# Two-layer encoder: spatial gating or attention, memory attention, gated feed-forward

A Trainium2 kernel in Tile, and a series of changes to it. Each change is traced through the code, then its result is given.

Each of two layers runs a mixing part (spatial gating in layer 0, rotary self-attention in layer 1, memory attention in both), an output projection and a gated feed-forward part. TensorE multiplies F32R operands split into `hi` and `lo` as three products, accumulating in PSUM tiles of tags "acc" and "m"; ScalarE and VectorE do the splits, exponentials and copies and, with GpSimd for the inverse roots, the norms. A Python clock ticks twice per four-chunk weight unit, eight times per `linear`, and `later` queues work by tick and then by queueing order, which interleaves attention, turns and memory loads with the matmuls when the code is traced. The traces below count clocks and ticks from the start of layer 1. Most intermediates are 2 KiB tiles of tag "a" from a pool of 36 in the mix parts, and turns go through TensorE into a `misc` tile (four slots in the mix parts) or through a DMA transpose. Tile derives all waits from the traced reads and writes, and a slot returns when the last access of its tile is done.

## The inputs

The reference program's inputs, by name, type and shape:

~~~text
x: float32 [1, 256, 2048]
mem: float32 [1, 256, 2048]
g_mix: float32 [2, 2048]
g_ffn: float32 [2, 2048]
w_in_a: float32 [1, 2048, 3584]
g_v_a: float32 [1, 1536]
w_spatial: float32 [1, 12, 128, 128]
b_spatial: float32 [1, 12, 128]
w_in_b: float32 [1, 2048, 3072]
g_q_b: float32 [1, 128]
g_k_b: float32 [1, 128]
g_mem: float32 [2, 2048]
w_mem_kv: float32 [2, 2048, 1024]
g_mq: float32 [2, 128]
g_mk: float32 [2, 128]
w_out: float32 [2, 2048, 2048]
w_gate_up: float32 [2, 2048, 11264]
w_down: float32 [2, 5632, 2048]
~~~

## The kernel

This version passes the check below.

~~~python
from contextlib import ExitStack
import numpy as np
import concourse.bass as bass
import concourse.tile as tile
from concourse import mybir
from concourse.masks import make_identity
from concourse._compat import with_exitstack
F32 = mybir.dt.float32
F32R = mybir.dt.float32r
U16 = mybir.dt.uint16
AF = mybir.ActivationFunctionType
ALU = mybir.AluOpType
AX = mybir.AxisListType
P = 128
D = 2048
S = 256
DEPTH = 2
HD = 128
TOK = 1536
MEMW = 512
DFF = 5632
GRID_W = 64
ROPE_THETA = 10000.0
EPS = 1e-6
NB = 512
NT = S // P
KD = D // P
KC2 = 2
KC4 = 4
MIX_TILES = 36
FFN_TILES = 26
W_TILES = 3
RAW_TILES = 4
KC3 = 3
COLUMNS = ("mix", "ffn", "mem")
class Parts:
    def __init__(self):
        self.ap, self.whole = {}, {}
    def put(self, kc, t, hi, lo):
        self.ap[kc, t] = (hi, lo)
    def get(self, kc, t):
        return self.ap[kc, t]
@with_exitstack
def encoder(ctx: ExitStack, tc: tile.TileContext, x, x_t, mem, mem_t, columns, w_in_a, g_v_a, spatial_t, w_in_b,
            g_q_b, g_k_b, w_mem_kv, g_mq, g_mk, w_out, w_gate_up, w_down, rope_c, rope_s, out):
    nc = tc.nc
    PS = bass.MemoryType.PSUM
    const = ctx.enter_context(tc.tile_pool(name="const", bufs=1))
    xp = ctx.enter_context(tc.tile_pool(name="xp", bufs=1))
    hp = ctx.enter_context(tc.tile_pool(name="hp", bufs=16))
    wp = ctx.enter_context(tc.tile_pool(name="wp", bufs=W_TILES))
    kp = ctx.enter_context(tc.tile_pool(name="kp", bufs=2))
    sp = ctx.enter_context(tc.tile_pool(name="sp", bufs=4))
    psa = ctx.enter_context(tc.tile_pool(name="psa", bufs=4, space=PS))
    room = {}
    uid = [0]
    def nm(s):
        uid[0] += 1
        return f"{s}_{uid[0]}"
    def big(dt=F32, shape=None):
        return room["p"].tile(shape or [P, NB], dt, tag="a", name=nm("a"))
    def small(n, long=False):
        return sp.tile([P, n], F32, tag=f"{'r' if long else 's'}{n}", name=nm(f"s{n}"), bufs=8 if long else 6)
    def open_rooms(scope, name, tiles, banks):
        room["p"] = scope.enter_context(tc.tile_pool(name=name, bufs=tiles, reuse_waits="tile"))
        room["m"] = scope.enter_context(tc.tile_pool(name=f"ps_{name}", bufs=4 // banks, space=PS))
        room["banks"] = banks
    def banks2():
        return room["m"].tile([P, 2, NB], F32, tag="m", name=nm("m"))
    def misc():
        if room["banks"] == 2:
            return banks2()[:, 0]
        return room["m"].tile([P, NB], F32, tag="m", name=nm("m"))
    def v4(a):
        return a.rearrange("p (c n) -> p c n", n=P)
    def bcast4(col):
        return col.unsqueeze(2).to_broadcast([P, 4, P])
    junk = kp.tile([P, 2 * P], F32, name="junk", bufs=1)
    clock = [0]
    queue = []
    def later(delay, fn):
        queue.append((clock[0] + delay, len(queue), fn))
    def tick():
        clock[0] += 1
        run_due(clock[0])
    def run_due(until):
        while True:
            due = sorted(q for q in queue if q is not None and q[0] <= until)
            if not due:
                return
            queue[due[0][1]] = None
            due[0][2]()
    def flush():
        run_due(1 << 30)
    ident = const.tile([P, P], F32, name="ident")
    make_identity(nc, ident)
    mhalf = const.tile([P, 8], F32, name="mhalf")
    nc.gpsimd.memset(mhalf, -0.5)
    X2 = [[xp.tile([P, 2, NB], F32, name=f"x_{t}_{i}") for i in range(2)] for t in range(NT)]
    X = [[X2[t][j // 2][:, j % 2] for j in range(4)] for t in range(NT)]
    def load_x(t, j):
        nc.sync.dma_start(X[t][j], x[0, t * P:(t + 1) * P, j * NB:(j + 1) * NB])
    cols = const.tile([P, len(COLUMNS) * 32 + 12], F32, name="cols")
    bcol = cols[:, len(COLUMNS) * 32:]
    def gslice(kind, l):
        at = 32 * COLUMNS.index(kind) + 16 * l
        return cols[:, at:at + 16]
    ghead, rope_t = {}, {}
    def held(tile, behind):
        nc.gpsimd.tensor_scalar(tile, behind, 1.0, 0.0, ALU.mult, ALU.add)
    def load_tables(l, behind=None):
        names = [(f"mq{l}", g_mq[l], True), (f"mk{l}", g_mk[l], False)]
        if l:
            names += [("q", g_q_b[0], True), ("k", g_k_b[0], False)]
            r = big()
            for i, (key, src) in enumerate((("c", rope_c), ("s", rope_s))):
                rope_t[key] = v4(r)[:, NT * i:NT * i + NT]
                nc.gpsimd.dma_start(rope_t[key], src.rearrange("(t p) d -> p t d", p=P))
        t = big()
        for i, (key, src, query) in enumerate(names):
            ghead[key] = t[:, i * P:(i + 1) * P]
            if behind is not None:
                held(ghead[key][:, :1], behind)
            nc.gpsimd.dma_start(ghead[key], src.partition_broadcast(P))
            if query:
                nc.gpsimd.tensor_scalar(ghead[key], ghead[key], HD ** -0.5, 0.0, ALU.mult, ALU.add)
    def rsqrt_mean(ss, n, width, r=None):
        m = small(n)
        nc.gpsimd.tensor_scalar(m, ss, 1.0 / width, EPS, ALU.mult, ALU.add)
        if r is None:
            r = small(n, long=True)
        nc.gpsimd.tensor_tensor(r, m, mhalf[:, :n], ALU.pow)
        return r
    def split(src, shape):
        hi = big(F32R, shape)
        lo = big(F32R, shape)
        nc.scalar.copy(hi, src)
        nc.vector.tensor_tensor(lo, src, hi.bitcast(F32), ALU.subtract)
        return hi, lo
    def matmul3(out, a, b, start, stop):
        nc.tensor.matmul(out, lhsT=a[0], rhs=b[0], start=start, stop=False)
        nc.tensor.matmul(out, lhsT=a[1], rhs=b[0], start=False, stop=False)
        nc.tensor.matmul(out, lhsT=a[0], rhs=b[1], start=False, stop=stop)
    def transpose4(src, dst):
        for c in range(4):
            nc.tensor.transpose(dst[:, c * P:(c + 1) * P], src[:, c * P:(c + 1) * P], ident)
    def turned(src, ticks, then, over=False, copy=nc.scalar.copy):
        a, b = big(F32, [P, 4, P]), big(F32, [P, 4, P])
        planes, back = [i.bitcast(U16).rearrange("p c n -> p (c n)") for i in (a, b)]
        copy(planes.rearrange("p (h n) -> p h n", h=2), src.bitcast(U16).rearrange("p (n h) -> p h n", h=2))
        nc.scalar.dma_start_transpose(back.rearrange("p (c n) -> p c n", n=P), planes)
        def finish():
            words = src.rearrange("p (c n) -> p c n", c=4) if over else a
            halves = (src.bitcast(U16) if over else planes).rearrange("p (n h) -> p n h", h=2)
            copy(halves, back.rearrange("p (h n) -> p n h", h=2))
            then(words)
        later(ticks, finish)
    def square_sum(src, out):
        for i in range(2):
            nc.scalar.activation(junk, src[:, 2 * P * i:2 * P * (i + 1)], AF.Square, accum_out=out[:, i:i + 1])
    def norm_piece(src, t, j, g, parts, keep):
        tp = misc()
        transpose4(src, tp)
        gained(tp, t, j, g, parts, keep)
        return tp
    def kept(dt, shape):
        return hp.tile(shape, dt, tag="h", name=nm("h"))
    def gained(tp, t, j, g, parts, keep):
        hi = keep(F32R, [P, 4, P])
        lo = keep(F32R, [P, 4, P])
        for c in range(4):
            gc = g[:, 4 * j + c:4 * j + c + 1]
            nc.scalar.activation(hi[:, c, :], v4(tp)[:, c, :], AF.Copy, scale=gc)
            nc.vector.scalar_tensor_tensor(lo[:, c, :], v4(tp)[:, c, :], gc, hi[:, c, :].bitcast(F32), ALU.mult,
                                           ALU.subtract)
            parts.put(4 * j + c, t, hi[:, c, :], lo[:, c, :])
        parts.whole[j, t] = hi, lo
    def gained_pair(src, i, g, parts, keep):
        hi = keep(F32R, [P, 2, S])
        lo = keep(F32R, [P, 2, S])
        for c in range(2):
            gc = g[:, 2 * i + c:2 * i + c + 1]
            nc.scalar.activation(hi[:, c], src[:, c], AF.Copy, scale=gc)
            nc.vector.scalar_tensor_tensor(lo[:, c], src[:, c], gc, hi[:, c].bitcast(F32), ALU.mult, ALU.subtract)
            for t in range(NT):
                ts = slice(t * P, (t + 1) * P)
                parts.put(2 * i + c, t, hi[:, c, ts], lo[:, c, ts])
    class Norm:
        def __init__(self):
            self.ss = [small(8, long=True) for _ in range(NT)]
        def add(self, src, t, j):
            square_sum(src, self.ss[t][:, 2 * j:2 * j + 2])
        def finish(self, out=(None, None)):
            self.r = []
            for t in range(NT):
                tot = small(1)
                nc.vector.tensor_reduce(tot, self.ss[t], AX.X, ALU.add)
                self.r.append(rsqrt_mean(tot, 1, D, out[t]))
    def halves(raw, n, step=KC4):
        hi = wp.tile([P, KC4, NB], F32R, tag="whi", name=nm("whi"))[:, :n]
        lo = wp.tile([P, KC4, NB], F32R, tag="wlo", name=nm("wlo"))[:, :n]
        for c in range(0, n, step):
            cut = slice(c, min(c + step, n))
            nc.scalar.copy(hi[:, cut], raw[:, cut])
            nc.vector.tensor_tensor(lo[:, cut], raw[:, cut], hi[:, cut].bitcast(F32), ALU.subtract)
        return [(hi[:, c, :], lo[:, c, :]) for c in range(n)]
    class Linear:
        def __init__(self, parts, w, n0, nk=KD):
            self.parts, self.w, self.n0, self.left, self.first, self.raw = parts, w, n0, nk, True, {}
            self.acc = [psa.tile([P, NB], F32, tag="acc", name=nm("acc")) for _ in range(NT)]
        def fetch(self, k0, n, cuts=None, engine=nc.sync):
            if k0 not in self.raw:
                self.raw[k0] = wp.tile([P, KC4, NB], F32, tag="raw", name=nm("raw"), bufs=RAW_TILES)
            for c, m in cuts or [(0, n)]:
                src = self.w[(k0 + c) * P:(k0 + c + m) * P, self.n0:self.n0 + NB]
                engine.dma_start(self.raw[k0][:, c:c + m], src.rearrange("(c p) n -> p c n", p=P))
        def run(self, units, step=KC2):
            for k0, n in units:
                if k0 not in self.raw:
                    self.fetch(k0, n)
                raw = self.raw.pop(k0)
                parts = halves(raw[:, :n], n, step)
                for s in range(0, n, KC2):
                    m = min(KC2, n - s)
                    self.left -= m
                    for t in range(NT):
                        for c in range(m):
                            matmul3(self.acc[t], self.parts.get(k0 + s + c, t), parts[s + c],
                                    self.first and c == 0, self.left == 0 and c == m - 1)
                    self.first = False
                    tick()
            return self.acc
    kd = [(k, KC4) for k in range(0, KD, KC4)]
    def linear(parts, w, n0, units=kd, nk=KD):
        return Linear(parts, w, n0, nk).run(units)
    def activation_sums(a0, a1, apart=False):
        if apart:
            q = room["p"].tile([P, KC3, NB], F32, tag="T", name=nm("T"), bufs=2)[:, 0].rearrange("p (c n) -> p c n", n=P)
        else:
            q = big(F32, [P, 4, P])
        nc.vector.tensor_tensor(q[:, 0], a1[:, 0], a1[:, 1], ALU.subtract)
        nc.vector.tensor_tensor(q[:, 2], a1[:, 0], a0[:, 0], ALU.subtract)
        nc.vector.tensor_tensor(q[:, 1], a0[:, 0], q[:, 0], ALU.subtract)
        nc.vector.tensor_tensor(q[:, 3], a0[:, 1], q[:, 1], ALU.subtract)
        if apart:
            hi, lo = [kp.tile([P, 4, P], F32R, tag="sg", name=nm("sg"), bufs=2) for _ in range(2)]
            nc.scalar.copy(hi, q)
            nc.vector.tensor_tensor(lo, q, hi.bitcast(F32), ALU.subtract)
        else:
            hi, lo = split(q, [P, 4, P])
        return [(hi[:, i, :], lo[:, i, :]) for i in range(4)]
    class Columns(list):
        def __init__(self, whole):
            self.whole = whole
            super().__init__(whole[:, n] for n in range(2))
    class Pair:
        def __init__(self, parts, sums, w, na, nb, order, fast, into=None, onto=None):
            self.parts, self.sums, self.w, self.na, self.nb = parts, sums, w, na, nb
            self.into, self.onto = into, onto
            self.bank, self.two, self.part, self.ready = {}, {}, {}, {}
            self.order, self.fast = order, fast
            some = [i for i in order if i in fast]
            many = len(order) - len(some)
            self.of = {1: len(some), 5: len(some), 6: len(some), 7: len(some), 8: 2 * many}
            self.most = len(some) + 2 * many
            self.inmost = some[-1] if some else None
            self.out = into
        def run(self, follow=None):
            for n, i in enumerate(self.order):
                self.prepare(i)
                if n + 1 < len(self.order):
                    self.prepare(self.order[n + 1])
                elif follow:
                    follow.prepare(follow.order[0])
                (self.seven if i in self.fast else self.eight)(i, *self.ready.pop(i))
                if i == self.inmost:
                    self.inner()
        def prepare(self, i):
            if i in self.ready:
                return
            raw = self.fetch(i)
            self.ready[i] = (raw,)
            if i in self.fast:
                T = room["p"].tile([P, KC3, NB], F32, tag="T", name=nm("T"), bufs=2)
                w01 = raw[:, 0].unsqueeze(1).to_broadcast([P, 2, NB])
                nc.vector.tensor_tensor(T[:, :2], raw[:, 1:4:2], w01, ALU.add)
                nc.vector.tensor_tensor(raw[:, 0], T[:, 0], raw[:, 3], ALU.add)
                nc.vector.tensor_tensor(T[:, 2], raw[:, 0], raw[:, 2], ALU.add)
                self.ready[i] = raw, T
        def fetch(self, i):
            raw = wp.tile([P, KC4, NB], F32, tag="raw", name=nm("raw"), bufs=RAW_TILES)
            rows = slice(2 * i * P, (2 * i + 2) * P)
            for cut, n0 in ((slice(1, 3), self.na), (slice(0, 4, 3), self.nb)):
                nc.sync.dma_start(raw[:, cut], self.w[rows, n0:n0 + NB].rearrange("(c p) n -> p c n", p=P))
            return raw
        def add(self, name, a, b):
            if name not in self.bank:
                if name in (1, 5, 6, 7):
                    both = (1, 6) if name in (1, 6) else (5, 7)
                    self.two[both] = banks2()
                    self.bank.update({one: self.two[both][:, i] for i, one in enumerate(both)})
                else:
                    self.bank[name] = psa.tile([P, NB], F32, tag="acc", name=nm("acc"))
            self.part.setdefault(name, 0)
            self.part[name] += 1
            matmul3(self.bank[name], a, b, self.part[name] == 1, self.part[name] == self.of.get(name, self.most))
        def seven(self, i, raw, T):
            t2, w00, w10, w11 = halves(raw, KC4)
            t1, t3, t4 = halves(T, KC3)
            get, (q5, s2, q7, q3) = self.parts.get, self.sums[i]
            k0, k1 = 2 * i, 2 * i + 1
            inner = [(1, get(k0, 0), w00), (6, s2, t2), (5, q5, t1), (7, q7, t3)]
            outer = [(2, get(k1, 0), w10), (3, q3, w11), (4, get(k1, 1), t4)]
            if self.bank:
                inner, outer = inner[:2] + outer[:2], inner[2:] + outer[2:]
            for some in (inner, outer):
                for name, a, b in some:
                    self.add(name, a, b)
                tick()
        def eight(self, i, raw):
            done = i == self.order[-1]
            w01, w00, w10, w11 = halves(raw, 4)
            get, k0, k1 = self.parts.get, 2 * i, 2 * i + 1
            for t, names in ((0, (2, 3)), (1, (4, 8))):
                for name, pair in zip(names, ((w00, w10), (w01, w11))):
                    self.add(name, get(k0, t), pair[0])
                    self.add(name, get(k1, t), pair[1])
                if done:
                    self.outer(t)
                tick()
        def inner(self):
            b = self.bank
            E = room["p"].tile([P, 4, NB], F32, tag="e", name=nm("e"), bufs=1)
            nc.scalar.copy(E[:, 0], b[1])
            nc.vector.tensor_tensor(E[:, 3], b[6], E[:, 0], ALU.subtract)
            nc.vector.tensor_tensor(E[:, 1:3], self.two[5, 7], E[:, 3:].to_broadcast([P, 2, NB]), ALU.add)
            nc.vector.tensor_tensor(E[:, 3], b[5], E[:, 2], ALU.add)
            if self.into:
                for t in range(NT):
                    later(1 + t, lambda t=t: self.add_inner(E, t))
            self.whole = E
            self.out = self.into or [[E[:, 2 * t + n] for n in range(2)] for t in range(NT)]
        def add_inner(self, E, t):
            o = self.into[t]
            if t:
                nc.vector.tensor_tensor(o[0], o[0], E[:, 2], ALU.subtract)
                nc.vector.tensor_tensor(o[1], o[1], E[:, 3], ALU.add)
            else:
                nc.vector.tensor_tensor(o.whole, o.whole, E[:, :2], ALU.add)
        def outer(self, t):
            o = self.out
            for n, name in enumerate(((2, 3), (4, 8))[t]):
                op = ALU.subtract if name == 4 and not self.into else ALU.add
                nc.vector.tensor_tensor(o[t][n], self.bank[name], o[t][n], op)
            if self.onto:
                nc.gpsimd.dma_start(self.onto[t], self.whole[:, 2 * t:2 * t + 2], accum_op=ALU.add)
    def head_norm(acc, r, gain, rope=False):
        ss = small(8)
        for t in range(NT):
            for h in range(4):
                hs = slice(h * P, (h + 1) * P)
                nc.scalar.activation(junk[:, :P], acc[t][:, hs], AF.Square, scale=r[t],
                                     accum_out=ss[:, 4 * t + h:4 * t + h + 1])
        rh = rsqrt_mean(ss, 8, HD)
        res = []
        for t in range(NT):
            rr = small(4)
            nc.vector.tensor_scalar(rr, rh[:, 4 * t:4 * t + 4], r[t], None, ALU.mult)
            qn = big()
            for h in range(4):
                hs = slice(h * P, (h + 1) * P)
                nc.vector.scalar_tensor_tensor(qn[:, hs], acc[t][:, hs], rr[:, h:h + 1], gain, ALU.mult, ALU.mult)
            if rope:
                q5 = qn.rearrange("p (n a h e) -> p n a h e", a=2, h=2, e=32)
                t1 = big()
                nc.vector.tensor_tensor(v4(t1), v4(qn), rope_t["c"][:, t, :].unsqueeze(1).to_broadcast([P, 4, P]), ALU.mult)
                t2 = big()
                t25 = t2.rearrange("p (n a h e) -> p n a h e", a=2, h=2, e=32)
                rs4 = rope_t["s"][:, t, :].rearrange("p (a h e) -> p a h e", h=2, e=32)
                for h in range(2):
                    nc.vector.tensor_tensor(t25[:, :, :, h, :], q5[:, :, :, 1 - h, :],
                                            rs4[:, :, h, :].unsqueeze(1).to_broadcast([P, 4, 2, 32]), ALU.mult)
                nc.vector.tensor_tensor(t1, t1, t2, ALU.add)
                qn = t1
            res.append(qn)
        return res
    def heads_T(qn, dma=False):
        hi = [big(F32R, [P, 2, S]) for _ in range(2)]
        lo = [big(F32R, [P, 2, S]) for _ in range(2)]
        def halves_of(t, whole):
            ts = slice(t * P, (t + 1) * P)
            for pr in range(2):
                src = whole[:, 2 * pr:2 * pr + 2, :]
                nc.scalar.copy(hi[pr][:, :, ts], src)
                nc.vector.tensor_tensor(lo[pr][:, :, ts], src, hi[pr][:, :, ts].bitcast(F32), ALU.subtract)
        for t in range(NT):
            if dma:
                turned(qn[t], 3, lambda whole, t=t: halves_of(t, whole), True, nc.vector.tensor_copy)
            else:
                tp = misc()
                transpose4(qn[t], tp)
                halves_of(t, v4(tp))
        return hi, lo
    def attend(qn, waits, keys, values, kv_of, kc0, parts, dma=None, dma_heads=False):
        st = {}
        def head(p, h):
            return p[0][h // 2][:, h % 2, :], p[1][h // 2][:, h % 2, :]
        def queries():
            st["qT"] = heads_T(qn, dma_heads)
        def scores(pr):
            for h in (2 * pr, 2 * pr + 1):
                kp_ = head(keys(), kv_of(h))
                qp_ = head(st["qT"], h)
                sc = misc()
                for t in range(NT):
                    ts = slice(t * P, (t + 1) * P)
                    matmul3(sc[:, t * S:(t + 1) * S], (qp_[0][:, ts], qp_[1][:, ts]), kp_, True, True)
                nmx = small(2)
                nc.vector.tensor_reduce(nmx, sc.rearrange("p (t k) -> p t k", t=NT), AX.X, ALU.max, negate=True)
                pe = big()
                sm = small(2)
                for t in range(NT):
                    nc.scalar.activation(pe[:, t * S:(t + 1) * S], sc[:, t * S:(t + 1) * S], AF.Exp,
                                         bias=nmx[:, t:t + 1], accum_out=sm[:, t:t + 1])
                rcp = small(2)
                nc.vector.reciprocal(rcp, sm)
                for t in range(NT):
                    nc.vector.tensor_scalar(pe[:, t * S:(t + 1) * S], pe[:, t * S:(t + 1) * S], rcp[:, t:t + 1], None,
                                            ALU.mult)
                st["p", h] = pe
        def turn(pr):
            for h in (2 * pr, 2 * pr + 1):
                pn = st["p", h]
                if dma:
                    def halves_of(whole, h=h):
                        hi, lo = split(whole.rearrange("p (t k) n -> p k t n", t=NT), [P, 2, NT, P])
                        st["t", h] = [a.rearrange("p k t n -> p (k t n)") for a in (hi, lo)]
                    turned(pn, 3, halves_of, True, dma)
                    continue
                pt = misc()
                for t in range(NT):
                    for kc in range(2):
                        nc.tensor.transpose(pt[:, kc * S + t * P:kc * S + (t + 1) * P],
                                            pn[:, t * S + kc * P:t * S + (kc + 1) * P], ident)
                st["t", h] = split(pt, [P, NB])
        def weigh(pr):
            V = values()
            po = misc()
            for hh in range(2):
                h = 2 * pr + hh
                kv = kv_of(h)
                phi, plo = st["t", h]
                for kc in range(2):
                    vhi, vlo = V[kc]
                    vs, ks = slice(kv * P, (kv + 1) * P), slice(kc * S, (kc + 1) * S)
                    matmul3(po[:, hh * S:(hh + 1) * S], (vhi[:, vs], vlo[:, vs]), (phi[:, ks], plo[:, ks]),
                            kc == 0, kc == 1)
            hi, lo = split(po.rearrange("p (h s) -> p h s", h=2), [P, 2, S])
            for hh in range(2):
                for t in range(NT):
                    ts = slice(t * P, (t + 1) * P)
                    parts.put(kc0 + 2 * pr + hh, t, hi[:, hh, ts], lo[:, hh, ts])
        later(waits[0], queries)
        for wait, f in zip(waits[1:], (scores, turn, weigh)):
            for pr in range(2):
                later(wait + pr, lambda f=f, pr=pr: f(pr))
    def scaled(acc, r):
        res = []
        for t in range(NT):
            hi = big(F32R)
            lo = big(F32R)
            nc.scalar.activation(hi, acc[t], AF.Copy, scale=r[t])
            nc.vector.scalar_tensor_tensor(lo, acc[t], r[t], hi.bitcast(F32), ALU.mult, ALU.subtract)
            res.append((hi, lo))
        return res
    mem_r = [const.tile([P, 1], F32, name=f"mem_r{t}") for t in range(NT)]
    class Memory:
        def __init__(self, l):
            self.l, self.parts, self.r = l, Parts(), mem_r
            if l == 0:
                self.norm = Norm()
        def prep(self, delay, apart, behind=None):
            def load(i):
                m = big(shape=[P, 2, S])
                if behind:
                    held(m[:, 0, :1], behind.r[0])
                nc.gpsimd.dma_start(m, mem_t[:, 2 * i:2 * i + 2])
                later(3, lambda: gained_pair(m, i, gslice("mem", self.l), self.parts, big))
                if self.l == 0:
                    j, t = i // 2, i % 2
                    rows = big()
                    held(rows[:, :1], behind.r[0])
                    nc.gpsimd.dma_start(rows, mem[0, t * P:(t + 1) * P, j * NB:(j + 1) * NB])
                    later(3, lambda: squares(rows, j, t))
            def squares(rows, j, t):
                self.norm.add(rows, t, j)
                if (j, t) == (3, NT - 1):
                    self.norm.finish(self.r)
            for i in range(8):
                later(delay + apart * i, lambda i=i: load(i))
        def keys(self):
            acc = linear(self.parts, w_mem_kv[self.l], 0)
            kn = head_norm(acc, self.r, ghead[f"mk{self.l}"])
            def turn():
                self.kT = heads_T(kn)
            later(4, turn)
        def values(self):
            self.V = scaled(linear(self.parts, w_mem_kv[self.l], NB), self.r)
        def attend(self, acc, r, parts, waits, dma):
            attend(head_norm(acc, r, ghead[f"mq{self.l}"]), waits, lambda: self.kT, lambda: self.V, lambda h: h, TOK // P,
                   parts, dma)
    def add_residual(acc, j, norm, g, parts, dma):
        def turn(t):
            if dma:
                turned(X[t][j], 2, lambda a: gained(a.rearrange("p c n -> p (c n)"), t, j, g, parts, kept))
            else:
                norm_piece(X[t][j], t, j, g, parts, kept)
            norm.add(X[t][j], t, j)
            if j == 3 and t == NT - 1:
                norm.finish()
        for t in range(NT):
            if acc:
                nc.vector.tensor_tensor(X[t][j], acc[t], X[t][j], ALU.add)
            later(1 + t, lambda t=t: turn(t))
    def residual_turns(j, norm, g, parts):
        add_residual(None, j, norm, g, parts, j < 2)
    hT = Parts()
    norm = Norm()
    for l in range(DEPTH):
        scope = ExitStack()
        open_rooms(scope, f"mix{l}", MIX_TILES, 1)
        cat = Parts()
        m = Memory(l)
        if l == 0:
            w = w_in_a[0]
            v = [[None] * 3 for _ in range(NT)]
            sb = [[None] * 3 for _ in range(NT)]
            ssv = [small(6, long=True) for _ in range(NT)]
            rv = [None] * NT
            wsT = [None] * 3
            gv = [None] * 3
            def load_spatial(i):
                wsT[i] = big()
                nc.gpsimd.dma_start(v4(wsT[i]), spatial_t[i])
                gv[i] = big()
                nc.gpsimd.dma_start(gv[i], g_v_a[0, i * NB:(i + 1) * NB].partition_broadcast(P))
            def gate_rms(t):
                tot = small(1)
                nc.vector.tensor_reduce(tot, ssv[t], AX.X, ALU.add)
                rv[t] = rsqrt_mean(tot, 1, TOK)
                for c in range(3):
                    nc.vector.scalar_tensor_tensor(v[t][c], v[t][c], rv[t], gv[c], ALU.mult, ALU.mult)
            def gate(t, c):
                sps = misc()
                for g in range(4):
                    gs = slice(g * P, (g + 1) * P)
                    nc.tensor.matmul(sps[:, gs], lhsT=wsT[c][:, gs], rhs=v[t][c][:, gs], start=True, stop=True)
                sb[t][c] = v[t][c]
                nc.vector.tensor_tensor(v4(sb[t][c]), v4(sps), bcast4(bcol[:, 4 * c:4 * c + 4]), ALU.add)
            def turn_u(us, t, c):
                def parts(whole):
                    hi, lo = split(whole, [P, 4, P])
                    for i in range(4):
                        cat.put(4 * c + i, t, hi[:, i, :], lo[:, i, :])
                turned(us, 3, parts, True)
            def load_turned(i):
                turned_x[i] = big(shape=[P, 2, S])
                nc.sync.dma_start(turned_x[i], x_t[:, 2 * i:2 * i + 2])
            def first_piece(i):
                gained_pair(turned_x.pop(i), i, gslice("mix", 0), hT, kept)
            def first_squares(j):
                for t in range(NT):
                    norm.add(X[t][j], t, j)
            def warm_up(n):
                bank = misc()
                for _ in range(n):
                    nc.tensor.matmul(bank[:, :P], lhsT=ident, rhs=ident, start=True, stop=True)
            turned_x = {}
            lin = Linear(hT, w, TOK)
            nc.scalar.dma_start(cols, columns)
            load_turned(0)
            lin.fetch(0, KC4, [(0, 1)], nc.scalar)
            nc.scalar.activation(junk[:, :8], mhalf, AF.Square)
            warm_up(12)
            lin.fetch(0, KC4, [(1, 1)])
            load_turned(1)
            lin.fetch(0, KC4, [(2, 2)])
            for i in (2, 3):
                load_turned(i)
            lin.fetch(4, KC4, [(0, 2), (2, 2)])
            for i in (4, 5):
                load_turned(i)
            first_piece(0)
            first_piece(1)
            lin.run([(0, KC4)], 1)
            lin.fetch(8, KC4, [(0, 2), (2, 2)])
            for i in (6, 7):
                load_turned(i)
            for i in (2, 3):
                first_piece(i)
            lin.run([(4, KC4)])
            lin.fetch(12, KC4, [(0, 2), (2, 2)])
            for i in (4, 5):
                first_piece(i)
            lin.run([(8, KC4)])
            for i in (6, 7):
                first_piece(i)
            lin.run([(12, KC4)])
            acc = lin.acc
            for j in range(4):
                later(j, lambda j=j: [load_x(t, j) for t in range(NT)])
                later(2 + j, lambda j=j: first_squares(j))
            later(6, norm.finish)
            later(7, lambda: load_tables(0, norm.r[0]))
            m.prep(7, 2, norm)
            for i in range(3):
                later(10 + i, lambda i=i: load_spatial(i))
            def gated(c, acc):
                for t in range(NT):
                    v[t][c] = big()
                    nc.scalar.activation(v[t][c], acc[t], AF.Gelu, scale=norm.r[t])
                    square_sum(v[t][c], ssv[t][:, 2 * c:2 * c + 2])
            later(7, lambda: gated(0, acc))
            for c in (1, 2):
                gated(c, linear(hT, w, TOK + c * NB))
            for t in range(NT):
                gate_rms(t)
                for c in range(3):
                    later(3 + 3 * t + c, lambda t=t, c=c: gate(t, c))
            m.attend(linear(hT, w, 2 * TOK), norm.r, cat, (4, 13, 17, 26), nc.scalar.copy)
            m.keys()
            m.values()
            for c in range(3):
                acc = linear(hT, w, c * NB)
                for t in range(NT):
                    u = big()
                    nc.scalar.activation(u, acc[t], AF.Gelu, scale=norm.r[t])
                    nc.vector.tensor_tensor(u, u, sb[t][c], ALU.mult)
                    later(1 + t, lambda u=u, t=t, c=c: turn_u(u, t, c))
        else:
            w = w_in_b[0]
            own = {}
            load_tables(1)
            m.prep(28, 2)
            acc = linear(hT, w, TOK)
            kn = head_norm(acc, norm.r, ghead["k"], True)
            def turn_k(kn=kn):
                own["k"] = heads_T(kn, True)
            later(7, turn_k)
            own["v"] = scaled(linear(hT, w, TOK + MEMW), norm.r)
            for c in range(3):
                acc = linear(hT, w, c * NB)
                attend(head_norm(acc, norm.r, ghead["q"], True), ((4, 8, 12, 15), (4, 8, 12, 15), (5, 6, 11, 14))[c],
                       lambda: own["k"], lambda: own["v"], lambda h, c=c: (4 * c + h) // 3, 4 * c, cat,
                       None, c < 2)
            m.attend(linear(hT, w, TOK + 2 * MEMW), norm.r, cat, (4, 13, 18, 20), None)
            m.keys()
            m.values()
        hF = Parts()
        norm = Norm()
        units = kd if l else [(12, KC4), (0, KC4), (4, KC4), (8, KC4)]
        for j in range(4):
            acc = linear(cat, w_out[l], j * NB, units)
            add_residual(acc, j, norm, gslice("ffn", l), hF, j < 3)
        room.clear()
        scope.close()
        scope = ExitStack()
        open_rooms(scope, f"ffn{l}", FFN_TILES, 2)
        sums = {}
        fast = (0, 1, 2)
        def feature_sums(i):
            j, c = i // 2, 2 * (i % 2)
            whole = []
            for t in range(NT):
                hi, lo = hF.whole[j, t]
                a = big(F32, [P, 2, P])
                nc.vector.tensor_tensor(a, hi[:, c:c + 2].bitcast(F32), lo[:, c:c + 2].bitcast(F32), ALU.add)
                whole.append(a)
            sums[i] = activation_sums(*whole)
        for i in fast:
            later(2 + 2 * i, lambda i=i: feature_sums(i))
        hT = Parts()
        next_norm = Norm()
        for chunk in (range(0, 4), range(4, 8), range(8, 11)):
            aT, aS, half = Parts(), {}, {}
            last = chunk[-1] == 10
            quick = [2 * f + 1 for f in (chunk[:1 + l] if last else (*chunk[:2], chunk[-1]))]
            def turn_a(a, t, f, ticks, aT=aT, aS=aS, half=half, quick=quick, ends=chunk[-1]):
                turned(a, ticks, lambda whole: split_a(whole, t, f, aT, aS, half, quick, ends), True)
            def split_a(whole, t, f, aT, aS, half, quick, ends):
                i = 2 * f + 1
                if i in quick and f < ends:
                    half[i, t] = big(F32, [P, 2, P])
                    nc.scalar.copy(half[i, t], whole[:, 2:4])
                    if t == NT - 1:
                        aS[i] = activation_sums(half[i, 0], half[i, 1])
                hi, lo = split(whole, [P, 4, P])
                if i in quick and f == ends:
                    half[i, t] = whole[:, 2:4]
                    if t == NT - 1:
                        aS[i] = activation_sums(half[i, 0], half[i, 1], True)
                for i in range(4):
                    aT.put(4 * f + i, t, hi[:, i, :], lo[:, i, :])
            pairs = {}
            for f in chunk:
                order, some = ((3, 4, 5, 0, 6, 1, 7, 2), 2) if f == 0 else ((0, 3, 1, 4, 2, 5, 6, 7), 3)
                pairs[f] = Pair(hF, sums, w_gate_up[l], f * NB, DFF + f * NB, order, fast[:some])
            for f, g in pairs.items():
                g.run(pairs.get(f + 1))
                for t in range(NT):
                    a = kp.tile([P, NB], F32, tag="sg", name=nm("sg"), bufs=2)
                    nc.scalar.activation(a, g.out[t][0], AF.Silu, scale=norm.r[t])
                    nc.vector.scalar_tensor_tensor(a, g.out[t][1], norm.r[t], a, ALU.mult, ALU.mult)
                    wait, ticks = (3, 2) if f == chunk[-1] else (11, 3)
                    later(wait + t, lambda a=a, t=t, f=f, ticks=ticks: turn_a(a, t, f, ticks))
            every = [2 * f + c for f in chunk for c in range(2)]
            pairs = []
            for jj in range(2):
                some = quick if l or not last or not jj else []
                order = [i for i in every if i not in some]
                for n, i in enumerate(some):
                    order.insert(1 + n + jj if last else (0, 2, 4 + (not jj))[n], i)
                into = [Columns(X2[t][jj]) for t in range(NT)] if last else None
                onto = None if last else [X2[t][jj] for t in range(NT)]
                pairs.append(Pair(aT, aS, w_down[l], 2 * jj * NB, (2 * jj + 1) * NB, order, some, into, onto))
            for jj, g in enumerate(pairs):
                g.run(None if jj else pairs[1])
                for j in (2 * jj, 2 * jj + 1):
                    if last and l < DEPTH - 1:
                        residual_turns(j, next_norm, gslice("mix", l + 1), hT)
                    elif last:
                        for t in range(NT):
                            parts = 2 if j == 3 and t == NT - 1 else 1
                            for i in range(parts):
                                cs = slice(i * NB // parts, (i + 1) * NB // parts)
                                eng = nc.scalar if i else nc.sync
                                eng.dma_start(out[0, t * P:(t + 1) * P, j * NB + cs.start:j * NB + cs.stop],
                                              X[t][j][:, cs])
        norm = next_norm
        room.clear()
        scope.close()
    flush()
def rope_tables():
    n = HD // 4
    rows, cols = np.divmod(np.arange(S), GRID_W)
    freqs = np.float32(ROPE_THETA) ** (-np.arange(n, dtype=np.float32) / np.float32(n))
    ar = rows.astype(np.float32)[:, None] * freqs
    ac = cols.astype(np.float32)[:, None] * freqs
    c = np.concatenate([np.cos(ar), np.cos(ar), np.cos(ac), np.cos(ac)], axis=-1)
    s = np.concatenate([-np.sin(ar), np.sin(ar), -np.sin(ac), np.sin(ac)], axis=-1)
    return c.astype(np.float32), s.astype(np.float32)
_INS = ["x", "x_t", "mem", "mem_t", "columns", "w_in_a", "g_v_a", "spatial_t", "w_in_b", "g_q_b", "g_k_b", "w_mem_kv",
        "g_mq", "g_mk", "w_out", "w_gate_up", "w_down"]
def laid_out(inputs):
    given = {name: np.asarray(a) for name, a in inputs.items()}
    def turned(a):
        return a[0].T.reshape(KD, P, S).transpose(1, 0, 2)
    given["x_t"], given["mem_t"] = turned(given["x"]), turned(given["mem"])
    vectors = [given[f"g_{kind}"].reshape(2 * KD, P).T for kind in COLUMNS]
    given["columns"] = np.concatenate(vectors + [given["b_spatial"][0].T], axis=1)
    given["spatial_t"] = given["w_spatial"][0].reshape(3, 4, P, P).transpose(0, 3, 1, 2)
    return {name: np.ascontiguousarray(given[name]) for name in _INS}
def kernel(**inputs):
    import concourse.bacc as bacc
    from concourse.bass_utils import run_bass_kernel_spmd
    nc = bacc.Bacc("TRN2", target_bir_lowering=False, num_devices=1)
    given = laid_out(inputs)
    given["rope_c"], given["rope_s"] = rope_tables()
    arrays, args = {}, []
    for name, a in given.items():
        arrays[f"in_{name}"] = a
        args.append(nc.dram_tensor(f"in_{name}", a.shape, mybir.dt.from_np(a.dtype), kind="ExternalInput").ap())
    args.append(nc.dram_tensor("out_0", (1, S, D), F32, kind="ExternalOutput").ap())
    with tile.TileContext(nc, schedule_with_timeline_sim=True) as tc:
        encoder(tc, *args)
    res = run_bass_kernel_spmd(nc, [arrays], core_ids=[0])
    return res.results[0]["out_0"]
~~~

## The check

Each version is built for the chip and then run in the instruction-level simulator with its race detector on. The run must end, and the outputs must be finite and agree with the reference within bounds. A version can fail by a data race (a PSUM bank conflict among them), a semaphore race, a deadlock, NaN or inf, wrong values, a read of memory that it has not written, or a refusal by the build. The simulator fills memory that was never written with NaN and refuses most reads of bytes that still belong to an earlier tile. Tile gives a tile its slot at its first write; tiles of one tag take their slots in the order in which the code first writes them, while other ready work may be reordered; a deadlock over slots is found when the kernel is built.

## Change 1, to the kernel above

~~~diff
--- before.py
+++ after.py
@@ -650,10 +650,9 @@
             own["v"] = scaled(linear(hT, w, TOK + MEMW), norm.r)
             for c in range(3):
                 acc = linear(hT, w, c * NB)
-                attend(head_norm(acc, norm.r, ghead["q"], True), ((4, 8, 12, 15), (4, 8, 12, 15), (5, 6, 11, 14))[c],
-                       lambda: own["k"], lambda: own["v"], lambda h, c=c: (4 * c + h) // 3, 4 * c, cat,
-                       None, c < 2)
-            m.attend(linear(hT, w, TOK + 2 * MEMW), norm.r, cat, (4, 13, 18, 20), None)
+                attend(head_norm(acc, norm.r, ghead["q"], True), (5, 6, 11, 14), lambda: own["k"], lambda: own["v"],
+                       lambda h, c=c: (4 * c + h) // 3, 4 * c, cat)
+            m.attend(linear(hT, w, TOK + 2 * MEMW), norm.r, cat, (4, 13, 18, 20), False)
             m.keys()
             m.values()
         hF = Parts()
~~~

The change turns layer 1's self-attention queries for the first two column groups through TensorE instead of DMA, gives all three groups the waits (5, 6, 11, 14), and passes False to `m.attend`. Two things are to be checked: whether the tiles `heads_T(kn, True)` fills are written before `scores` reads `own["k"]`, and whether the 36 slots of tag "a" in `mix1` can serve the tiles in first-write order without a cyclic wait.

`turn_k` is queued at clock 8 for tick 15, where `heads_T(kn, True)` calls `turned` twice with 3 ticks. Both `finish` calls, traced at tick 18, write every slice of `hi` and `lo`. The first attend is queued at clock 24, so its `scores(0)` is traced at tick 30, and Tile orders its matmuls behind those writes.

At tick 45 tag "a" holds 1 gain tile, 2 for key heads 2 and 3, 4 of `own["v"]`, 14 memory parts, one loaded `m`, 4 of `cat` and 8 in `st["t", h]`: 34. With `hi[0]` and `lo[0]` it is 36, and `hi[1]` waits. `weigh(0)` of `c` 1, queued at clock 32, precedes `scores(0)` of `c` 2 at tick 46; its `po` is the third "m" tile counting two `tp`, and its matmuls free four slots.

At ticks 51 to 55, 29 lasting tiles meet eight of `turn` and four of memory `queries`. At the first stall "m" holds one `pt` and two `tp`, at the second two `tp` and a `po`. Each `po` fits and frees four.

Verdict: it passes the check.

Result: the version passed the check.

## Change 2, on top of change 1

~~~diff
--- before.py
+++ after.py
@@ -144,15 +144,15 @@
     def transpose4(src, dst):
         for c in range(4):
             nc.tensor.transpose(dst[:, c * P:(c + 1) * P], src[:, c * P:(c + 1) * P], ident)
-    def turned(src, ticks, then, over=False, copy=nc.scalar.copy):
+    def turned(src, ticks, then, over=False):
         a, b = big(F32, [P, 4, P]), big(F32, [P, 4, P])
         planes, back = [i.bitcast(U16).rearrange("p c n -> p (c n)") for i in (a, b)]
-        copy(planes.rearrange("p (h n) -> p h n", h=2), src.bitcast(U16).rearrange("p (n h) -> p h n", h=2))
+        nc.scalar.copy(planes.rearrange("p (h n) -> p h n", h=2), src.bitcast(U16).rearrange("p (n h) -> p h n", h=2))
         nc.scalar.dma_start_transpose(back.rearrange("p (c n) -> p c n", n=P), planes)
         def finish():
             words = src.rearrange("p (c n) -> p c n", c=4) if over else a
             halves = (src.bitcast(U16) if over else planes).rearrange("p (n h) -> p n h", h=2)
-            copy(halves, back.rearrange("p (h n) -> p n h", h=2))
+            nc.scalar.copy(halves, back.rearrange("p (h n) -> p n h", h=2))
             then(words)
         later(ticks, finish)
     def square_sum(src, out):
@@ -384,29 +384,24 @@
                 qn = t1
             res.append(qn)
         return res
-    def heads_T(qn, dma=False):
+    def heads_T(qn):
         hi = [big(F32R, [P, 2, S]) for _ in range(2)]
         lo = [big(F32R, [P, 2, S]) for _ in range(2)]
-        def halves_of(t, whole):
+        for t in range(NT):
             ts = slice(t * P, (t + 1) * P)
+            tp = misc()
+            transpose4(qn[t], tp)
             for pr in range(2):
-                src = whole[:, 2 * pr:2 * pr + 2, :]
+                src = v4(tp)[:, 2 * pr:2 * pr + 2, :]
                 nc.scalar.copy(hi[pr][:, :, ts], src)
                 nc.vector.tensor_tensor(lo[pr][:, :, ts], src, hi[pr][:, :, ts].bitcast(F32), ALU.subtract)
-        for t in range(NT):
-            if dma:
-                turned(qn[t], 3, lambda whole, t=t: halves_of(t, whole), True, nc.vector.tensor_copy)
-            else:
-                tp = misc()
-                transpose4(qn[t], tp)
-                halves_of(t, v4(tp))
         return hi, lo
-    def attend(qn, waits, keys, values, kv_of, kc0, parts, dma=None, dma_heads=False):
+    def attend(qn, waits, keys, values, kv_of, kc0, parts, dma=False):
         st = {}
         def head(p, h):
             return p[0][h // 2][:, h % 2, :], p[1][h // 2][:, h % 2, :]
         def queries():
-            st["qT"] = heads_T(qn, dma_heads)
+            st["qT"] = heads_T(qn)
         def scores(pr):
             for h in (2 * pr, 2 * pr + 1):
                 kp_ = head(keys(), kv_of(h))
@@ -435,7 +430,7 @@
                     def halves_of(whole, h=h):
                         hi, lo = split(whole.rearrange("p (t k) n -> p k t n", t=NT), [P, 2, NT, P])
                         st["t", h] = [a.rearrange("p k t n -> p (k t n)") for a in (hi, lo)]
-                    turned(pn, 3, halves_of, True, dma)
+                    turned(pn, 3, halves_of, True)
                     continue
                 pt = misc()
                 for t in range(NT):
@@ -627,7 +622,7 @@
                 gate_rms(t)
                 for c in range(3):
                     later(3 + 3 * t + c, lambda t=t, c=c: gate(t, c))
-            m.attend(linear(hT, w, 2 * TOK), norm.r, cat, (4, 13, 17, 26), nc.scalar.copy)
+            m.attend(linear(hT, w, 2 * TOK), norm.r, cat, (4, 13, 17, 26), True)
             m.keys()
             m.values()
             for c in range(3):
@@ -641,11 +636,11 @@
             w = w_in_b[0]
             own = {}
             load_tables(1)
-            m.prep(28, 2)
+            m.prep(20, 2)
             acc = linear(hT, w, TOK)
             kn = head_norm(acc, norm.r, ghead["k"], True)
             def turn_k(kn=kn):
-                own["k"] = heads_T(kn, True)
+                own["k"] = heads_T(kn)
             later(7, turn_k)
             own["v"] = scaled(linear(hT, w, TOK + MEMW), norm.r)
             for c in range(3):
~~~

The change removes the DMA path from `heads_T`, fixes the copies of `turned` on ScalarE, makes `dma` a flag, and calls `m.prep(20, 2)` in layer 1. Two things are to be checked: whether the 36 slots of tag "a" can hold the memory parts from their new ticks without a cyclic wait, and whether `turn_k` fills `own["k"]` before any `scores` reads it.

The `gained_pair` calls are traced at ticks 23 to 37. At tick 37 `queries` of `c` 1 meets 2 table tiles, 4 key, 4 value, 14 memory parts, one `m` and 8 in `st["t", h]`: 33. Three of its tiles fit. `weigh(0)` of `c` 0 follows at tick 38; its `po` is the third "m" tile counting two `tp`, and its matmuls free four slots of tag "a".

At tick 45 the count is 1 gain tile, 2 key, 4 value, 16 memory, 4 `cat` and 8 in `st["t", h]`: 35. `hi[0]` is the 36th. `weigh(0)` of `c` 1, queued at clock 32, precedes `scores(0)` of `c` 2 at tick 46, so its `po` is third again and frees four. At ticks 52 to 55 memory `queries` stalls beside `turn`; "m" then holds three tiles, and each `po` of `c` 2 fits and frees four.

`turn_k` runs at tick 15, and `heads_T(kn)` writes `hi` and `lo` there from `tp`. The first `scores` is traced at tick 30, behind those writes.

Verdict: it passes the check.

Result: the version passed the check.

## Change 3, to the kernel above

~~~diff
--- before.py
+++ after.py
@@ -641,7 +641,7 @@
             w = w_in_b[0]
             own = {}
             load_tables(1)
-            m.prep(28, 2)
+            m.prep(20, 2)
             acc = linear(hT, w, TOK)
             kn = head_norm(acc, norm.r, ghead["k"], True)
             def turn_k(kn=kn):
~~~

The change starts layer 1's loading and splitting of the memory features eight ticks earlier, with the DMA turns of queries and keys kept. Two things are to be checked: whether every tile of tag "a" in `mix1` can get one of 36 slots without waiting on later work, and whether the `hi` and `lo` of `heads_T`, first written in `finish`, are complete before `scores` reads them.

Each `linear` makes eight ticks, so layer 1 queues the attends of `c` 1 and 2 at clocks 32 and 40, and `m.prep(20, 2)` traces its `gained_pair` calls at ticks 23 to 37. At tick 45, after `turn(1)` of `c` 1, `queries` of `c` 2 meets 1 gain tile, 2 for key heads 2 and 3, 4 of `own["v"]`, 16 memory parts, 4 of `cat` and 8 in `st["t", h]`: 35. `hi[0]` takes slot 36; the subtraction into `lo[0]` has none.

The eight leave when `weigh` of `c` 1 reads them, from tick 47. Its `po` is the fifth "m" tile, after two `tp` and two `sc` of `scores(0)` at tick 46. All four slots stay until `lo[0]` is written. Memory parts wait for `m.values`, whose "acc" pair stands behind two pairs that `head_norm` drains into later "a" tiles. The circle is closed.

The second place is sound: `finish` comes three ticks after `queries`, `scores` four. The build still stops on the missing slot.

Verdict: it deadlocks.

Result: the version deadlocked.

~~~text
DeadlockException: Deadlock detected!
Tile a_1511_9021 (needed by I-9029, InstTensorTensor from kernel.py::395) is waiting for a slot of tag 'a' of pool 'mix1' (bufs=36); all of that tag's slots are held by a_1243_7660, a_1302_8035, a_1304_8037, a_1309_8058, a_1310_8059, a_1311_8062, a_1312_8063, a_1329_8198, a_1330_8199, a_1348_8279, a_1349_8280, a_1354_8319, a_1355_8320, a_1368_8371, a_1369_8372, a_1374_8411, a_1375_8412, a_1413_8570, a_1414_8571, a_1419_8610, a_1420_8611, a_1444_8696, a_1445_8697, a_1450_8747, a_1451_8748, a_1453_8786, a_1454_8787, a_1495_8968, a_1496_8969, a_1498_8977, a_1499_8978, a_1504_9006, a_1505_9007, a_ [cut]
[cut]
~~~

## Change 4, to the kernel above

~~~diff
--- before.py
+++ after.py
@@ -27,9 +27,9 @@
 KD = D // P
 KC2 = 2
 KC4 = 4
-MIX_TILES = 36
+MIX_TILES = 40
 FFN_TILES = 26
-W_TILES = 3
+W_TILES = 2
 RAW_TILES = 4
 KC3 = 3
 COLUMNS = ("mix", "ffn", "mem")
@@ -641,7 +641,7 @@
             w = w_in_b[0]
             own = {}
             load_tables(1)
-            m.prep(28, 2)
+            m.prep(20, 2)
             acc = linear(hT, w, TOK)
             kn = head_norm(acc, norm.r, ghead["k"], True)
             def turn_k(kn=kn):
@@ -650,7 +650,7 @@
             own["v"] = scaled(linear(hT, w, TOK + MEMW), norm.r)
             for c in range(3):
                 acc = linear(hT, w, c * NB)
-                attend(head_norm(acc, norm.r, ghead["q"], True), ((4, 8, 12, 15), (4, 8, 12, 15), (5, 6, 11, 14))[c],
+                attend(head_norm(acc, norm.r, ghead["q"], True), ((4, 8, 13, 16), (4, 8, 13, 16), (5, 6, 11, 14))[c],
                        lambda: own["k"], lambda: own["v"], lambda h, c=c: (4 * c + h) // 3, 4 * c, cat,
                        None, c < 2)
             m.attend(linear(hT, w, TOK + 2 * MEMW), norm.r, cat, (4, 13, 18, 20), None)
~~~

The change gives the mix pools 40 tiles and `whi` and `wlo` two buffers each, starts layer 1's memory preparation at tick 20, and delays `turn` and `weigh` for two column groups. Two things are to be checked: whether two `whi` and `wlo` buffers suffice where `seven` calls `halves` twice, and whether 40 slots of tag "a" carry `mix1` without a cyclic wait.

`seven` calls `halves(raw, KC4)` and `halves(T, KC3)`, each taking one `whi` and one `wlo`. Their matmuls are all traced before the next `halves`, and `prepare` uses only "raw" and "T". Two buffers per tag therefore cover the two live pairs. Two 8 KiB buffers leave and four 2 KiB tiles come, so SBUF use falls.

At tick 39 tag "a" holds 2 table, 4 key, 4 value, 16 memory, 8 `st["t", h]` and 2 `qn` tiles: 36. Both `back` tiles are read by copies that need no slot, and `hi` and `lo` of `c` 1 make 40. At tick 46 the count is 1 gain, 2 key, 4 value, 16 memory, 4 `cat`, 8 turned and 4 query tiles: 39. The first `pe` is the 40th, and the second `sc` frees `hi[0]` and `lo[0]`; tick 47 repeats this for `hi[1]` and `lo[1]`.

At tick 52, 29 lasting tiles, 8 turned and 4 memory queries make 41, so one `lo` waits. Tag "m" then holds two `tp`; `po` of `weigh(0)` takes a free slot, and its matmuls release four tiles.

Verdict: it passes the check.

Result: the version passed the check.

## Change 5, on top of change 4

~~~diff
--- before.py
+++ after.py
@@ -27,9 +27,9 @@
 KD = D // P
 KC2 = 2
 KC4 = 4
-MIX_TILES = 40
+MIX_TILES = 36
 FFN_TILES = 26
-W_TILES = 2
+W_TILES = 3
 RAW_TILES = 4
 KC3 = 3
 COLUMNS = ("mix", "ffn", "mem")
~~~

The change returns `MIX_TILES` to 36 and `W_TILES` to 3, keeping `m.prep(20, 2)` and the later `turn` and `weigh` waits. Two things are to be checked: whether 36 slots of tag "a" carry layer 1's memory parts beside the attention tiles without a cyclic wait, and whether each `weigh` at the kept waits finds `st["t", h]` filled and writes `cat` before `w_out` reads it.

Layer 1 queues the attends of `c` 1 and 2 at clocks 32 and 40. Tick 45 traces `turn(0)` of `c` 1, then `queries` of `c` 2; tick 46 `turn(1)`, then `scores(0)`; tick 47 `scores(1)`; `weigh(0)` of `c` 1 comes at tick 48. Tag "a" keeps 1 gain, 2 key, 4 value, 16 memory and 4 `cat` tiles: 27. The two turns need 8, and after two `sc` the queries still keep `hi[1]` and `lo[1]`. That is 37 against 36: the last `lo` of `split` gets no slot.

`hi[1]`, `lo[1]` and the keys wait for the fourth `sc`; the turned tiles wait for `po` behind it. The four "m" slots hold the last `pt`, until that `lo` is written, and three `sc`, until `Exp` writes `pe` tiles that come later in tag "a". Memory parts wait for `m.values`, whose "acc" pair stands behind two that `head_norm` drains into later "a" tiles. Nothing can move.

The second place is sound: `turn` sets `st["t", h]` three ticks before each `weigh` of `c` 0 and 1, and these, at ticks 40 to 49, precede `w_out`, after tick 64.

Verdict: it deadlocks.

Result: the version deadlocked.

~~~text
DeadlockException: Deadlock detected!
Tile m_1533_9124 (needed by I-9125, InstMatmult from kernel.py::141) is waiting for a slot of tag 'm' of pool 'ps_mix1' (bufs=4); all of that tag's slots are held by m_1512_9044, m_1515_9053, m_1520_9070, m_1528_9107.
[cut]
~~~

## Change 6, to the kernel above

~~~diff
--- before.py
+++ after.py
@@ -650,9 +650,9 @@
             own["v"] = scaled(linear(hT, w, TOK + MEMW), norm.r)
             for c in range(3):
                 acc = linear(hT, w, c * NB)
-                attend(head_norm(acc, norm.r, ghead["q"], True), ((4, 8, 12, 15), (4, 8, 12, 15), (5, 6, 11, 14))[c],
+                attend(head_norm(acc, norm.r, ghead["q"], True), ((4, 8, 13, 18), (4, 8, 13, 16), (5, 6, 11, 14))[c],
                        lambda: own["k"], lambda: own["v"], lambda h, c=c: (4 * c + h) // 3, 4 * c, cat,
-                       None, c < 2)
+                       None if c else nc.vector.tensor_copy, c < 2)
             m.attend(linear(hT, w, TOK + 2 * MEMW), norm.r, cat, (4, 13, 18, 20), None)
             m.keys()
             m.values()
~~~

The change turns the probabilities of layer 1's first column group by DMA with VectorE copies and moves `turn` and `weigh` later for the first two groups. Two things are to be checked: whether `finish` sets `st["t", h]` for every head before `weigh` reads it, and whether the added `a` and `b` tiles of `turned` fit the 36 slots of tag "a" without a cyclic wait.

For `c` 0, queued at clock 24, `turn` runs at ticks 37 and 38, `finish` sets `st["t", h]` at 40 and 41, and `weigh` reads it at 42 and 43. For `c` 1, `turn` sets it directly at 45 and 46, before `weigh` at 48 and 49. This place holds.

The added `a` and `b` are gone by tick 46: the DMA has read `a` and `finish` has read `b`. Tag "a" then keeps 1 gain, 2 key, 4 value, 16 memory and 4 `cat` tiles: 27. `turn` of `c` 1 needs 8, and `queries` of `c` 2, traced at tick 45, keeps `hi[1]` and `lo[1]` until the fourth `sc`. That is 37 against 36, and the last `lo` of `split` waits.

`scores(1)` of `c` 2 is at tick 47, so `po` stands behind the fourth `sc`. The four "m" slots hold the last `pt`, which needs that `lo`, and three `sc`, which need later "a" tiles for `pe`. Memory parts wait for `m.values`, whose "acc" pair stands behind two that `head_norm` drains into later "a" tiles. The wait is cyclic.

Verdict: it deadlocks.

Result: the version deadlocked.

~~~text
DeadlockException: Deadlock detected!
Tile acc_1600_9463 (needed by I-9473, InstMatmult from kernel.py::141) is waiting for a slot of tag 'acc' of pool 'psa' (bufs=4); all of that tag's slots are held by acc_1463_8799, acc_1464_8800, acc_1552_9197, acc_1553_9198.
[cut]
~~~

## Change 7, to the kernel above

~~~diff
--- before.py
+++ after.py
@@ -641,7 +641,7 @@
             w = w_in_b[0]
             own = {}
             load_tables(1)
-            m.prep(28, 2)
+            m.prep(20, 2)
             acc = linear(hT, w, TOK)
             kn = head_norm(acc, norm.r, ghead["k"], True)
             def turn_k(kn=kn):
@@ -650,9 +650,9 @@
             own["v"] = scaled(linear(hT, w, TOK + MEMW), norm.r)
             for c in range(3):
                 acc = linear(hT, w, c * NB)
-                attend(head_norm(acc, norm.r, ghead["q"], True), ((4, 8, 12, 15), (4, 8, 12, 15), (5, 6, 11, 14))[c],
+                attend(head_norm(acc, norm.r, ghead["q"], True), ((4, 8, 13, 18), (4, 8, 13, 16), (5, 6, 11, 14))[c],
                        lambda: own["k"], lambda: own["v"], lambda h, c=c: (4 * c + h) // 3, 4 * c, cat,
-                       None, c < 2)
+                       None if c else nc.vector.tensor_copy, c < 2)
             m.attend(linear(hT, w, TOK + 2 * MEMW), norm.r, cat, (4, 13, 18, 20), None)
             m.keys()
             m.values()
~~~

The change turns the first column group's probabilities in layer 1 by DMA, moves `turn` and `weigh` later for two groups, and starts the memory preparation at tick 20. Two things are to be checked: whether 36 slots of tag "a" carry the tiles of `turned` beside the earlier memory parts without a cyclic wait, and whether `st["t", h]` is set before each `weigh`.

`m.prep(20, 2)` has all 16 memory parts written by tick 37. The `turned` tiles of `c` 0 pass: its DMA reads `a`, and `finish` at ticks 40 and 41 reads `b`. At tick 46 tag "a" keeps 1 gain, 2 key, 4 value, 16 memory and 4 `cat` tiles: 27. `turn` of `c` 1, at ticks 45 and 46, needs 8. `queries` of `c` 2, at tick 45, keeps `hi[1]` and `lo[1]` after `scores(0)`. The sum is 37, and the last `lo` of `split` finds all 36 slots taken.

The turned tiles leave through the `po` of each `weigh`, the first at tick 48, behind the fourth `sc` of `scores(1)` at 47; `hi[1]`, `lo[1]` and the keys need that `sc`. The four "m" slots hold the last `pt`, until the `lo` is written, and three `sc`, whose `pe` come later in tag "a". Memory parts wait for `m.values`, whose "acc" pair stands behind two that `head_norm` drains into later "a" tiles.

The second place is sound: `st["t", h]` is set two ticks before `weigh` for `c` 0 and three for `c` 1. The circle stops the build.

Verdict: it deadlocks.

Result: the version deadlocked.

~~~text
DeadlockException: Deadlock detected!
Tile m_1537_9124 (needed by I-9125, InstMatmult from kernel.py::141) is waiting for a slot of tag 'm' of pool 'ps_mix1' (bufs=4); all of that tag's slots are held by m_1516_9044, m_1519_9053, m_1524_9070, m_1532_9107.
[cut]
~~~

## Change 8, to the kernel above

~~~diff
--- before.py
+++ after.py
@@ -385,9 +385,11 @@
             res.append(qn)
         return res
     def heads_T(qn, dma=False):
-        hi = [big(F32R, [P, 2, S]) for _ in range(2)]
-        lo = [big(F32R, [P, 2, S]) for _ in range(2)]
+        hi, lo = [], []
         def halves_of(t, whole):
+            if not t:
+                for some in (hi, lo):
+                    some.extend(big(F32R, [P, 2, S]) for _ in range(2))
             ts = slice(t * P, (t + 1) * P)
             for pr in range(2):
                 src = whole[:, 2 * pr:2 * pr + 2, :]
@@ -641,7 +643,7 @@
             w = w_in_b[0]
             own = {}
             load_tables(1)
-            m.prep(28, 2)
+            m.prep(20, 2)
             acc = linear(hT, w, TOK)
             kn = head_norm(acc, norm.r, ghead["k"], True)
             def turn_k(kn=kn):
~~~

The change creates the `hi` and `lo` tiles of `heads_T` inside `halves_of` at its first call and starts layer 1's memory preparation at tick 20. Two things are to be checked: whether the returned lists are filled, with `t` 0 first, before `scores` indexes them, and whether the order of first writes lets 36 slots of tag "a" serve `mix1` without a cyclic wait.

`heads_T` returns the two list objects still empty on the DMA path. Both `finish` calls are queued for the same tick, `t` 0 first, so `if not t:` fills the lists before `t` 1 uses them. That is three ticks after `queries`; `scores` indexes them four ticks after, and the keys are filled at tick 18. This place holds.

A slot is taken at the first write, so creating the tiles later saves none. `m.prep(20, 2)` writes 16 memory parts by tick 37. At tick 45, after `turn(1)` of `c` 1, tag "a" holds 1 gain, 2 key, 4 value, 16 memory, 4 `cat` and 8 `st["t", h]` tiles: 35. In `queries` of `c` 2 `hi[0]` takes the 36th, and the subtraction into `lo[0]` waits.

The eight need `weigh` of `c` 1, from tick 47. Its `po` follows two `tp` and two `sc` of `scores(0)` at tick 46, and all four "m" slots stay until `lo[0]` is written. Memory parts wait for `m.values`, whose "acc" pair stands behind two that `head_norm` drains into later "a" tiles. The wait is cyclic.

Verdict: it deadlocks.

Result: the version deadlocked.

~~~text
DeadlockException: Deadlock detected!
Tile a_1512_9026 (needed by I-9029, InstTensorTensor from kernel.py::397) is waiting for a slot of tag 'a' of pool 'mix1' (bufs=36); all of that tag's slots are held by a_1243_7660, a_1305_8054, a_1306_8055, a_1307_8058, a_1308_8059, a_1315_8098, a_1317_8100, a_1329_8198, a_1330_8199, a_1348_8279, a_1349_8280, a_1354_8319, a_1355_8320, a_1364_8367, a_1365_8368, a_1370_8407, a_1371_8408, a_1413_8570, a_1414_8571, a_1419_8610, a_1420_8611, a_1440_8692, a_1441_8693, a_1446_8743, a_1447_8744, a_1453_8786, a_1454_8787, a_1495_8968, a_1496_8969, a_1498_8977, a_1499_8978, a_1504_9006, a_1505_9007, a_ [cut]
[cut]
~~~
